# A change to a kernel

A Trainium2 kernel in raw Bass. Each change is traced through the code before it is run; then its result is given, and at the end why.

## The inputs

From the reference program:

~~~python
D_MODEL = 1024
BATCH = 1
SEQ = 256
DEPTH = 2
RET_HEADS = 4
RET_DK = 128
RET_DV = 256
RET_QK = RET_HEADS * RET_DK
RET_V = RET_HEADS * RET_DV
RET_CHUNK = 128
ROPE_BASE = 10000.0
SB_HEADS = 8
SB_DH = 64
SB_W = SB_HEADS * SB_DH
SB_BLOCK = 128
FF = ((8 * D_MODEL + 3 * 256 - 1) // (3 * 256)) * 256
NORM_EPS = 1e-6
IN_SPLITS = (RET_QK, RET_QK, RET_V, RET_V, SB_W, SB_W, SB_W, D_MODEL, D_MODEL)
IN_COLS = sum(IN_SPLITS)
HEAD_DIM = 64
MLA_HEADS = 8
MLA_Q_RANK = 256
MLA_KV_RANK = 128
MLA_NOPE = 64
MLA_ROPE = 32
MLA_V = 64
DSA_HEADS = 4
IDX_HEADS = 8
IDX_DIM = 32
DSA_TOPK_MAX = 256
DIL_CONFIGS = ((128, 1), (512, 4), (2048, 16))
DIL_HEADS = 4
MIX_WIDTH = (MLA_HEADS + DSA_HEADS + DIL_HEADS) * HEAD_DIM
ROPE_THETA = 500000.0
ROT_HEAD_DIMS = HEAD_DIM // 4
ROT_IDX_DIMS = IDX_DIM // 4
Q_BLOCK = 128
N_GROUPS = 4
EXPERTS_PER_GROUP = 8
TOP_K_IN_GROUP = 2
EXPERT_HIDDEN = 256
DEEPNORM_ALPHA = (2.0 * DEPTH) ** 0.25
DEEPNORM_BETA = (8.0 * DEPTH) ** -0.25
def setup_inputs(seed=0):
    out = dict(first_inputs(seed))
    for name, value in second_inputs(seed + 1).items():
        if name != "x":
            out[name + "_2"] = value
    return out
def setup_inputs(seed=0):
    import zlib
    import numpy as np
    out = dict(_drawn_inputs(seed))
    spreads = {}
    factors = {'mla_q_norm_2': 8.0,
     'mla_kv_norm_2': 7.293,
     'router_group_b_2': 7.055,
     'router_expert_b_2': 6.209}
    for name, (base, spread) in spreads.items():
        noise = np.random.default_rng([zlib.crc32(name.encode()), seed]).standard_normal(out[name].shape)
        drawn = base * np.exp(spread * noise) if base else spread * noise
        out[name] = __import__('jax').numpy.asarray(drawn.astype(out[name].dtype))
    for name, factor in factors.items():
        out[name] = (out[name] * factor).astype(out[name].dtype)
    return out
~~~

## The kernel

This version passes the check below. Parts that the changes do not touch are left out, as marked.

~~~python
from contextlib import ExitStack
import concourse.bass as bass
import numpy as np
from concourse import mybir
F32 = mybir.dt.float32
F32R = mybir.dt.float32r
BF16 = mybir.dt.bfloat16
I32 = mybir.dt.int32
U32 = mybir.dt.uint32
ALU = mybir.AluOpType
ACT = mybir.ActivationFunctionType
AX_X = mybir.AxisListType.X
P = 128
LAYERS = 2
SEQ = 256
TT = SEQ // P
D = 1024
KT = D // P
BANKS = 8
RING = 6
HIGH = 3
EXPERT_SLOTS = 12
KINDS = ("gate", "up", "down")
UNIT = 2048
EPS = 1e-6
# ... lines 26 to 28 left out
FF = 2816
PAIRS = FF // (2 * P)
# ... lines 31 to 34 left out
TRI = SEQ + P
HM, NOPE, ROPE, VM = 8, 64, 32, 64
QR, KVR = 256, 128
HD = 64
HI, DI = 8, 32
HX = 4
# ... lines 41 to 61 left out
    def __init__(self, seq, after=None):
        self.start = {} if after is None else {r: after.end(r) for r in set(after.start) | set(after.per)}
        self.per, self.place = {}, {}
        for key, r in seq:
# ... lines 66 to 71 left out
    def before(self, key, layer, more=0):
# ... lines 73 to 78 left out
    def __init__(self, sem, per, start=0):
        self.sem, self.per, self.start = sem, per, start
    def at(self, layer, k):
        return layer * self.per + (self.start + k)
# ... lines 83 to 143 left out
    order = ["C", "A", "B", "q0", "q1", "uq", "ukv", "k0", "k1", "v0", "v1"]
# ... lines 145 to 155 left out
    half = DK // 2
# ... lines 157 to 163 left out
        for j0, i0, n, at in ((0, 0, SEQ, 0), (P, P, P, SEQ)):
# ... lines 165 to 168 left out
    for _, half in ROT.values():
# ... lines 170 to 187 left out
def build(nc, src, out, debug=None):
    banks = mixer_banks()
    units = mixer_units()
# ... lines 191 to 193 left out
    with ctx:
        def sb(name, shape, dt=F32):
            return ctx.enter_context(nc.sbuf_tensor(name, shape, dt))
        def sem(name):
            return ctx.enter_context(nc.semaphore(name))
        def signal(name, per, start=0):
            return Signal(sem(name), per, start)
# ... lines 201 to 209 left out
        def split(view, of_twins=None):
            for name, first, n, of in of_twins or twins:
                reach = sum((count - 1) * step for step, count in [list(d) for d in view.ap][1:])
                if name == view.tensor.name and first <= view.offset and view.offset + reach < first + n:
                    return bass.AP(of, view.offset - first, [[n, P]] + [list(d) for d in view.ap][1:])
            assert view.tensor.dtype == F32R
            return view
        ring, at = sb_split("ring", [P, RING, UNIT])
        twin(ring, at, 0, RING * UNIT)
        ident = sb("ident", [P, P])
        suffix = sb("suffix", [P, P])
        ones = sb("ones", [P, P])
        minus_half = sb("minus_half", [P, 4])
        lstat = sb("lstat", [P, 3, 4])
        H = sb("H", [P, TT, D])
        xn, at = sb_split("xn", [P, TT, D])
        twin(xn, at, 0, TT * D)
        T8, at = sb_split("T8", [P, KT, SEQ])
        twin(T8, at, 0, KT * SEQ)
        T8low = xn.rearrange("p t (k n) -> p (t k) n", n=SEQ)
        high, at = sb_split("high", [P, HIGH, UNIT])
        twin(high, at, 0, HIGH * UNIT)
        gains = sb("gains", [P, 2, KT])
        stat = sb("stat", [P, 8])
# ... lines 234 to 265 left out
        gfinal = carve(D)
# ... lines 267 to 280 left out
        rg = carve(TT, D)
        gr = carve(TT, D)
        gs = carve(TT, D)
# ... lines 284 to 294 left out
        guT = retT[:, 4:8, :]
        guTlow = retTlow[:, 0:4, :]
# ... lines 297 to 302 left out
        before = carve(P)
# ... lines 304 to 381 left out
        filled = [sem(f"filled{b}") for b in range(BANKS)]
        landed = [sem(f"landed{s}") for s in range(EXPERT_SLOTS)]
        unit_read = signal("unit_read", len(CHUNKS) + 3 + 1 + 3 + 2 * PAIRS - 1)
        high_done = signal("high_done", len(units.place))
        low_done = signal("low_done", len(units.place))
# ... lines 387 to 403 stand in the diff
        rotated = signal("rotated", 4)
# ... lines 405 to 429 left out
        ret_gated = signal("ret_gated", 2)
        rT_act = signal("rT_act", 4)
        rT_dve = signal("rT_dve", 4)
        ret_out = signal("ret_out", 4)
        sb_gated = signal("sb_gated", 4)
        merged = signal("merged", 4)
        mT_act = signal("mT_act", 4)
        mT_dve = signal("mT_dve", 4)
        g_silu = signal("g_silu", 2 * PAIRS)
        gu_mul = signal("gu_mul", 2 * PAIRS)
        gu_high = signal("gu_high", 2 * PAIRS)
        gu_done = signal("gu_done", 2 * PAIRS)
# ... lines 442 to 446 left out
        x_ready = signal("x_ready", 4, TT)
# ... lines 448 to 519 left out
        def bank_of(key):
            return ps[:, banks[key], :]
# ... lines 522 to 524 left out
        for kp in range(4):
# ... lines 526 to 549 left out
        for kp in range(4):
# ... lines 551 to 583 left out
        order = list(units.place)
# ... lines 585 to 590 left out
        units_per_step = order.index(("gate", 4)) - order.index(("gate", 2))
        def released(key, l, step=0):
            if key in said_at:
                return unit_read.sem, unit_read.at(l, said_at[key]) + step * said_per_step
            name, u = key
            fill = {"up": ("gu", 2 * u + 1), "down": ("ffn", 3), "w_ret_o": ("ret", 3), "w_sb_o": ("sb", 3),
                    "w_out": ("wo", 3)}.get(name, (name, 1))
            return filled[banks[fill]], banks.before(fill, l) + 1 + step
# ... lines 599 to 605 left out
        def released2(key, l):
            name = key[0]
            if name in KINDS:
                fill = ("gu", 0, key[2]) if name != "down" else ("yg", 0, key[2], 1)
                return filled[banks2[fill]], in_pass(fill, l, key[1]) + 1
            if key in said2_at:
                return unit_read2.sem, unit_read2.at(l, said2_at[key])
            fill = {"uq": ("uq", 3), "ukv": ("ukv", 3), "w_o_2": ("wo", 3)}.get(name, (name, 1))
# ... lines 614 to 624 stand in the diff
            nc.vector.wait_ge(high_done.sem, high_done.at(l, n + 1) + step * units_per_step)
            slot = ring[:, units[order[n]], :]
            nc.vector.tensor_tensor(split(slot), slot, split(high[:, n % HIGH, :]),
                                    ALU.subtract).then_inc(low_done.sem, 1)
        def high_part2(n, l):
            key = split2[n]
            nc.scalar.wait_ge(landed[units2[key]], (units2.before(key, l) + 1) * 16)
# ... lines 632 to 635 left out
        def low_part2(n, l):
            nc.vector.wait_ge(high2_done.sem, high2_done.at(l, n + 1))
            slot = ring[:, units2[split2[n]], 0:used(split2[n])]
            nc.vector.tensor_tensor(split(slot), slot, split(high[:, n % HIGH, 0:used(split2[n])]),
                                    ALU.subtract).then_inc(low2_done.sem, 1)
        def product3(acc, stationary, moving, start, stop, of=split):
            (sh, sl), (mh, ml) = [tuple(of(a) for a in pair) for pair in (stationary, moving)]
            nc.tensor.matmul(acc, sh, mh, start=start, stop=False)
            nc.tensor.matmul(acc, sh, ml, start=False, stop=False)
            return nc.tensor.matmul(acc, sl, mh, start=False, stop=stop)
# ... lines 646 to 656 left out
        def _(sp_):
            col = dict(CHUNKS)
            def source(key, l):
# ... lines 660 to 663 left out
                if name in ("gate", "up"):
                    w = src["w_gate_up"].rearrange("l (p k) n -> (l p) k n", k=KT)
                    first = (name == "up") * FF
# ... lines 667 to 677 left out
            def wait_released(key, l):
                sp_.wait_ge(*released(key, l))
            def on_all(row):
                return row.rearrange("(a d) -> a d", a=1).to_broadcast([P, row.shape[0]])
            table_small = [(freq[:, 0, :], src["c_freq"]), (freq[:, 1, :], src["c_sign"]),
# ... lines 683 to 689 stand in the diff
                    sp_.wait_ge(nT_dve.sem, nT_dve.at(l, 0))
# ... lines 691 to 698 stand in the diff
                    if l == 0 and n == RING:
                        for to, of in table_small:
                            sp_.dma_start(to, of, allow_slow_non_contiguous=True).then_inc(first_in, 16)
                    slot = units[key]
                    if n >= RING:
                        wait_released(order[n - RING], l)
# ... lines 705 to 738 left out
            def into2(key, width=None):
                name = key[0]
                if name in KINDS:
                    slot = expert_slots(name, key[2], key[3])
                    slot = slot if name == "down" else slot[:, KINDS.index(name), :]
                else:
                    slot = ring[:, units2[key], :]
# ... lines 746 to 755 left out
            for l in range(LAYERS):
                for n, key in enumerate(dense):
                    slot = units2[key]
# ... lines 759 to 811 left out
            sp_.wait_ge(x_ready.sem, x_ready.at(LAYERS, 0))
            sp_.dma_start(out.rearrange("b (t p) d -> (b p) t d", p=P), H[:]).then_inc(out_done, 16)
            sp_.wait_ge(out_done, 16)
        @block.tensor
        def _(pe):
            def claim(key, l, more=0):
                old = held_before(banks, key)
                if old is not None:
# ... lines 820 to 828 stand in the diff
                return T8[:, k, cols], T8low[:, k, cols]
            def keep_running(acc, n):
                for _ in range(n):
                    nc.tensor.matmul(acc, ones[:].bitcast(BF16)[:, 0:P],
                                     ones[:].bitcast(BF16).unsqueeze(1).to_broadcast([P, 2, 2 * P]),
# ... lines 834 to 843 stand in the diff
                                          start=(u == 0 and k == 0), stop=(u == 1 and k == 3))
                        if u == 1:
                            mm.then_inc(filled[banks[(c, t)]], 1)
                    if u == 0:
                        mm.then_inc(unit_read.sem, 1)
            def project_turned(c, l):
                for u in range(2):
                    w = weights((c, u), l)
                    for b in range(2):
                        acc = claim((c, b), l) if u == 0 else bank_of((c, b))
                        for j in range(2):
                            cols = slice((2 * b + j) * P, (2 * b + j + 1) * P)
# ... lines 856 to 858 left out
                        if u == 1:
                            mm.then_inc(filled[banks[(c, b)]], 1)
                    if u == 0:
                        mm.then_inc(unit_read.sem, 1)
            def turn(key, a, b, l):
                acc = claim(key, l)
                for j, block_ in enumerate((a, b)):
                    for t in range(TT):
# ... lines 867 to 875 stand in the diff
                    turn((name, b), lambda t: qk[:, which, t, 2 * b * P:(2 * b + 1) * P],
                         lambda t: qk[:, which, t, (2 * b + 1) * P:(2 * b + 2) * P], l)
            def triangle(key, kt_, qt_, l):
                acc = claim(key, l)
                nc.tensor.matmul(acc[:, 0:SEQ], kt_[:, 0:P], qt_, start=True, stop=True)
                nc.tensor.matmul(acc[:, SEQ:TRI], kt_[:, P:SEQ], qt_[:, P:SEQ], start=True,
                                 stop=True).then_inc(filled[banks[key]], 1)
# ... lines 883 to 900 left out
            def retention_out(h, l):
# ... lines 902 to 906 left out
                nc.tensor.matmul(acc[:, DV:2 * DV], ST[:, h, SEQ:TRI], v[1], start=False,
                                 stop=True).then_inc(filled[banks[("ro", h)]], 1)
            def output_product(name, w_name, aT, n_units, l, ready, per_unit):
# ... lines 910 to 926 stand in the diff
                for name, at in (("gate", 0), ("up", SEQ)):
                    w = weights((name, p), l, step)
                    for j in range(2):
                        key = ("gu", 2 * p + j)
                        acc = claim(key, l, step * 4) if name == "gate" else bank_of(key)
                        for k in range(KT):
                            if first and name == "gate" and j == 0:
                                pe.wait_ge(nT_dve.sem, nT_dve.at(l, 8 + k + 1))
                            mm = product3(acc[:, at:at + SEQ], [a[:, k, j * P:(j + 1) * P] for a in w], X(k),
                                          start=(k == 0), stop=(k == KT - 1))
                        if name == "up":
                            mm.then_inc(filled[banks[key]], 1)
                    if name == "gate":
# ... lines 940 to 965 stand in the diff
                project_turned("sk", l)
# ... lines 967 to 995 left out
                for kp in range(4):
                    turn(("rT", kp), lambda t: retn[:, t, 2 * kp * P:(2 * kp + 1) * P],
# ... lines 998 to 1010 stand in the diff
                down(0, l, 0, begin=True)
                with pe.Fori(0, (PAIRS - 3) // 2) as it:
# ... lines 1013 to 1150 left out
            for l in range(LAYERS):
# ... lines 1152 to 1244 left out
                def moe_pass(pass_):
# ... lines 1246 to 1326 left out
                    first = pass_ == 0
# ... lines 1328 to 1375 left out
        def _(act):
            def content(key, l, more=0):
# ... lines 1378 to 1389 stand in the diff
                                             scale=gains[:, w, 2 * kp + j:2 * kp + j + 1]).then_inc(nT_act.sem, 1)
            def leave(key, l, to, signal_, scale=1.0):
                nc.scalar.activation(to, content(key, l), ACT.Copy, scale=scale).then_inc(signal_.sem, 1)
            def leave_high(key, l, to, signal_):
                nc.scalar.activation(split(to), content(key, l)[:, 0:to.shape[1]],
# ... lines 1395 to 1410 stand in the diff
                        leave((name, b), l, flat(to[:, 2 * b:2 * b + 2, :]), sqk_in, scale)
                    high_parts(*{"sq": (8, 9), "sk": (10, 11)}[name])
# ... lines 1413 to 1470 left out
                for t in range(TT):
                    nc.scalar.activation(gs[:, t, :], gs[:, t, :], ACT.Sigmoid).then_inc(gates.sem, 1)
                high_parts(29, 33)
                for kp in range(4):
# ... lines 1475 to 1482 stand in the diff
                        if i >= 4:
                            act.wait_ge(gu_mul.sem, gu_mul.at(l, i - 3) + step * 4)
                        nc.scalar.activation(silu_g[:, i % 4, :], acc[:, 0:SEQ], ACT.Silu).then_inc(g_silu.sem, 1)
                first = order.index(("gate", 2))
# ... lines 1487 to 1490 left out
                with act.Fori(0, (PAIRS - 3) // 2) as it:
                    for p in (2, 3):
                        for n in range(3):
                            high_part(first + 1 + 3 * (p - 2) + n, l, it)
# ... lines 1495 to 1500 stand in the diff
                return bank2(key)
            def leave2(key, l, to, signal_, rows=P, width=512, scale=1.0, at=0):
                acc = content2(key, l)[0:rows, at:at + width]
                nc.scalar.activation(to, acc, ACT.Copy, scale=scale).then_inc(signal_.sem, 1)
# ... lines 1505 to 1511 left out
            for l in range(LAYERS):
# ... lines 1513 to 1522 left out
                for n, (lo, hi) in enumerate(((0, 256), (256, 384))):
                    for t in range(TT):
                        nc.scalar.activation(relu[:, t, lo:hi], U[:, t, lo:hi], ACT.Square,
                                             accum_out=lstat[:, 0, 2 * n + t:2 * n + t + 1]).then_inc(latent_sq.sem, 1)
# ... lines 1527 to 1620 left out
                def more_passes(done):
                    with act.If(passes <= done):
                        skip_pass(PASSES - done)
                    with act.Else():
                        moe_pass(done)
                        if done + 1 < PASSES:
                            more_passes(done + 1)
                more_passes(1)
        @block.vector
        def _(dve):
# ... lines 1631 to 1652 stand in the diff
                                                       op1=ALU.subtract).then_inc(nT_dve.sem, 1)
            def leave_low(key, l, to, high_, high_signal, k, signal_):
                dve.wait_ge(high_signal.sem, high_signal.at(l, k))
                nc.vector.tensor_tensor(split(to), content(key, l)[:, 0:to.shape[1]], split(high_),
                                        ALU.subtract).then_inc(signal_.sem, 1)
            def leave(key, l, to, signal_):
                nc.vector.tensor_copy(to, content(key, l)).then_inc(signal_.sem, 1)
# ... lines 1660 to 1672 left out
                                        ALU.mult).then_inc(rotated.sem, 1)
            def flat(a):
# ... lines 1675 to 1683 stand in the diff
                c1 = 6.28125
                c2 = float(np.float32(np.round((two_pi - c1) * 2 ** 20) / 2 ** 20))
# ... lines 1686 to 1705 left out
            def signs():
                dve.wait_ge(table_done, 3)
                for t in range(TT):
                    nc.vector.tensor_tensor(rotation[1][:, t, :], rotation[1][:, t, :], freq[:, 1, :],
                                            ALU.mult).then_inc(table_step, 1)
                dve.wait_ge(table_step, N_ANGLES + TT)
            for l in range(LAYERS):
                def low_parts(first, last):
# ... lines 1714 to 1721 stand in the diff
                for which, name in enumerate(("rq", "rk")):
                    low_parts(*((3, 3), (4, 5))[which])
# ... lines 1724 to 1735 left out
                for h in range(HS + 1):
# ... lines 1737 to 1741 left out
                    if h >= 1:
                        g = h - 1
                        dve.wait_ge(ln_done.sem, ln_done.at(l, g + 1))
                        nc.vector.scalar_tensor_tensor(out=sp[:, g, :], in0=z[:, g, :], scalar=0.0,
                                                       in1=lnt[:, g % 2, :], op0=ALU.max,
                                                       op1=ALU.add).then_inc(sp_done.sem, 1)
                    if h == 3:
                        low_part(14, l)
                    if h == 6:
# ... lines 1751 to 1756 stand in the diff
                    if h < HR:
                        acc = content(("ro", h), l)
# ... lines 1759 to 1802 left out
                for i in range(4):
                    t, cols = i // 2, slice(i % 2 * 512, (i % 2 + 1) * 512)
                    nc.vector.tensor_tensor(xn[:, t, cols], content(("ret", i), l), gr[:, t, cols],
                                            ALU.mult).then_inc(ret_out.sem, 1)
                low_parts(32, 33)
                for i in range(4):
# ... lines 1809 to 1835 stand in the diff
                            dve.wait_ge(gu_done.sem, gu_done.at(l, i - 3) + step * 4)
                        dve.wait_ge(g_silu.sem, g_silu.at(l, i + 1) + step * 4)
                        nc.vector.tensor_tensor(gu_full[:, i % 4, :], bank_of(("gu", i))[:, SEQ:2 * SEQ],
                                                silu_g[:, i % 4, :], ALU.mult).then_inc(gu_mul.sem, 1)
                first = order.index(("gate", 2))
# ... lines 1841 to 1844 left out
                with dve.Fori(0, (PAIRS - 3) // 2) as it:
                    for p in (2, 3):
                        for n in range(3):
                            low_part(first + 1 + 3 * (p - 2) + n, l, it)
# ... lines 1849 to 1860 stand in the diff
            def leave2(key, l, to, signal_, rows=P, width=512):
                nc.vector.tensor_copy(to, content2(key, l)[0:rows, 0:width]).then_inc(signal_.sem, 1)
# ... lines 1863 to 1875 left out
            for l in range(LAYERS):
# ... lines 1877 to 1926 left out
                for h in range(HI):
# ... lines 1928 to 1930 left out
                    for t, (lo, hi) in enumerate(((0, P), (P, TRI))):
# ... lines 1932 to 1934 left out
                        else:
                            last = nc.vector.scalar_tensor_tensor(out=score[:, lo:hi], in0=relu[:, h % 2, lo:hi],
# ... lines 1937 to 2074 left out
                for t in range(TT):
                    last = nc.vector.scalar_tensor_tensor(
# ... lines 2077 to 2087 left out
                def make_picks(four, pass_):
                    dve.wait_ge(rank_ready.sem, rank_ready.at(l, 1) + pass_)
                    for t in range(TT):
                        last = nc.vector.scalar_tensor_tensor(
# ... lines 2092 to 2114 left out
                def moe_pass(pass_):
# ... lines 2116 to 2145 left out
                    for d in range(DUOS):
# ... lines 2147 to 2158 left out
                        for half in range(2):
                            cols = slice(half * 512, (half + 1) * 512)
# ... lines 2161 to 2167 left out
                    for i in range(4):
                        t, cols = i // 2, slice(i % 2 * 512, (i % 2 + 1) * 512)
# ... lines 2170 to 2187 left out
                def more_passes(done):
# ... lines 2189 to 2191 left out
                    with dve.Else():
                        moe_pass(done)
                        if done + 1 < PASSES:
                            more_passes(done + 1)
                        else:
                            second_norm(PASSES)
                more_passes(1)
# ... lines 2199 to 2206 stand in the diff
                nc.gpsimd.affine_select(out=blocks, in_=blocks, pattern=[[0, 2], [1, P]], compare_op=ALU.is_gt,
                                        fill=0.0, base=0, channel_multiplier=-1).then_inc(signal_.sem, 1)
            pool.wait_ge(const_set, 1)
            inverse_rms(0, 0)
            for l in range(LAYERS):
# ... lines 2212 to 2219 left out
                for h in range(HR):
# ... lines 2221 to 2223 left out
                    nc.gpsimd.tensor_tensor(rstd[:, h, :], rstd[:, h, :], minus_half[:, 0:2],
                                            ALU.pow).then_inc(head_rstd.sem, 1)
                for h in range(HS):
                    causal(h, w_exp, w_masked, l)
                for i in (0, 2):
                    t, cols = i // 2, slice(i % 2 * 512, (i % 2 + 1) * 512)
                    pool.wait_ge(ret_out.sem, ret_out.at(l, i + 1))
                    pool.wait_ge(sb_gated.sem, sb_gated.at(l, i + 1))
                    nc.gpsimd.tensor_tensor(xn[:, t, cols], xn[:, t, cols], gs[:, t, cols],
                                            ALU.add).then_inc(merged.sem, 1)
                inverse_rms(l, 1)
                def split_product(i, step):
                    if i >= 4:
                        pool.wait_ge(unit_read.sem, unit_read.at(l, said_at["down", (i - 4) // 2])
                                     + step * said_per_step)
                    wait_apart(pool, gu_mul.sem, gu_mul.at(l, i + 1) + step * 4)
                    nc.gpsimd.tensor_copy(split(guT[:, i % 4, :]), gu_full[:, i % 4, :]).then_inc(gu_high.sem, 1)
                    pool.wait_ge(gu_high.sem, gu_high.at(l, i + 1) + step * 4)
                    nc.gpsimd.tensor_tensor(split(guTlow[:, i % 4, :]), gu_full[:, i % 4, :], split(guT[:, i % 4, :]),
                                            ALU.subtract).then_inc(gu_done.sem, 1)
# ... lines 2244 to 2308 left out
    src = {name: nc.dram_tensor(f"in_{name}", a.shape, mybir.dt.from_np(a.dtype), kind="ExternalInput").ap()
           for name, a in arrays.items()}
# ... lines 2311 to 2314 left out
~~~

## The check

Each version is built for the chip and then run in the instruction-level simulator with its race detector on. The run must end, and the outputs must be finite and agree with the reference within bounds. A version can fail by a data race, a semaphore race, a deadlock, NaN or inf, wrong values, a read of memory that it has not written, or a refusal by the build. The simulator fills memory that was never written with NaN and refuses most reads of bytes that still belong to an earlier tile.

## Change 1, to the kernel above

~~~diff
--- before.py
+++ after.py
@@ -387,17 +387,19 @@
         first_in = sem("first_in")
         ident_in = sem("ident_in")
         const_in = sem("const_in")
-        x_in = sem("x_in")
+        x_in = [sem(f"x_in{t}") for t in range(TT)]
+        first_high = sem("first_high")
+        first_low = sem("first_low")
         out_done = sem("out_done")
         const_set = sem("const_set")
         dve_step = sem("dve_step")
         act_step = sem("act_step")
         pool_step = sem("pool_step")
-        h_added = signal("h_added", 8, 3)
-        sumsq = signal("sumsq", 4)
+        h_added = signal("h_added", 8, 4)
+        sumsq = signal("sumsq", 8)
         gains_in = signal("gains_in", 32)
-        meansq = signal("meansq", 2)
-        rms = signal("rms", 2)
+        first_half = signal("first_half", 4)
+        rms = signal("rms", 4)
         xn_done = signal("xn_done", 4)
         nT_act = signal("nT_act", 16)
         nT_dve = signal("nT_dve", 16)
@@ -614,11 +616,25 @@
             return filled[banks2[fill]], banks2.before(fill, l) + 1
         def used(key):
             return 4 * COL2[key[0]][1] if key[0] in COL2 else UNIT
+        def first_high_part():
+            nc.scalar.wait_ge(landed[units[order[0]]], 16)
+            for n, done in enumerate((first_high, high_done.sem)):
+                cols = slice(n * UNIT // 2, (n + 1) * UNIT // 2)
+                nc.scalar.activation(split(high[:, 0, cols]), ring[:, units[order[0]], cols],
+                                     ACT.Copy).then_inc(done, 1)
+        def first_low_part():
+            for n, (ready, done) in enumerate(((first_high, first_low), (high_done.sem, low_done.sem))):
+                cols = slice(n * UNIT // 2, (n + 1) * UNIT // 2)
+                nc.vector.wait_ge(ready, 1)
+                slot = ring[:, units[order[0]], cols]
+                nc.vector.tensor_tensor(split(slot), slot, split(high[:, 0, cols]), ALU.subtract).then_inc(done, 1)
         def high_part(n, l, step=0):
             key = order[n]
             nc.scalar.wait_ge(landed[units[key]], (units.before(key, l) + 1 + step) * 16)
             if n >= HIGH:
                 nc.scalar.wait_ge(*released(order[n - HIGH], l, step))
+            elif l > 0:
+                nc.scalar.wait_ge(*released(order[n - HIGH], l - 1))
             nc.scalar.activation(split(high[:, n % HIGH, :]), ring[:, units[key], :],
                                  ACT.Copy).then_inc(high_done.sem, 1)
         def low_part(n, l, step=0):
@@ -683,7 +699,10 @@
                            (pos_i[:], src["positions_2"].rearrange("b (t p) -> p (b t)", p=P))]
             small = [(rope1, src["c_rope"]), (decay, src["c_decay"]), (suffix[:], src["c_suffix"]),
                      (gfinal, on_all(src["norm_final"]))]
-            sp_.dma_start(H[:], src["x"].rearrange("b (t p) d -> (b p) t d", p=P)).then_inc(x_in, 16)
+            for t in range(TT):
+                sp_.dma_start(H[:, t, :], src["x"].rearrange("b (t p) d -> (b p) t d", p=P)[:, t, :]).then_inc(x_in[t], 16)
+                if t == 0:
+                    sp_.dma_start(ident[:], src["c_ident"]).then_inc(ident_in, 16)
             for l in range(LAYERS):
                 if l > 0:
                     sp_.wait_ge(nT_act.sem, nT_act.at(l, 0))
@@ -691,8 +710,6 @@
                 for w, g in enumerate(("norm_mix", "norm_ffn")):
                     sp_.dma_start(gains[:, w, :], src[g][l].rearrange("(p k) -> p k", k=KT)).then_inc(gains_in.sem, 16)
                 for n, key in enumerate(order):
-                    if l == 0 and n == 1:
-                        sp_.dma_start(ident[:], src["c_ident"]).then_inc(ident_in, 16)
                     if l == 0 and n == 3:
                         for to, of in small:
                             sp_.dma_start(to, of, allow_slow_non_contiguous=True).then_inc(const_in, 16)
@@ -820,9 +837,12 @@
                     signal_, k = bank_read[old]
                     pe.wait_ge(signal_.sem, signal_.at(l, k) + more)
                 return bank_of(key)
-            def weights(key, l, step=0):
+            def weights(key, l, step=0, in_halves=False):
                 n = order.index(key)
-                pe.wait_ge(low_done.sem, low_done.at(l, n + 1) + step * units_per_step)
+                if in_halves:
+                    pe.wait_ge(first_low, 1)
+                else:
+                    pe.wait_ge(low_done.sem, low_done.at(l, n + 1) + step * units_per_step)
                 k = 8 if key[0] in ("gate", "up") else 4 if key[0] in dict(CHUNKS) else 2
                 return [a.rearrange("p (k n) -> p k n", k=k) for a in (high[:, n % HIGH, :], ring[:, units[key], :])]
             def X(k, cols=slice(None)):
@@ -834,10 +854,13 @@
                                      start=True, stop=True)
             def project(c, l, piece=None):
                 for u in range(2):
-                    w = weights((c, u), l)
+                    in_halves = piece is not None and l == 0 and u == 0
+                    w = weights((c, u), l, in_halves=in_halves)
                     for t in range(TT):
                         acc = claim((c, t), l) if u == 0 else bank_of((c, t))
                         for k in range(4):
+                            if in_halves and t == 0 and k == 2:
+                                pe.wait_ge(low_done.sem, 1)
                             if piece is not None and t == 0:
                                 pe.wait_ge(nT_dve.sem, nT_dve.at(l, piece + 4 * u + k + 1))
                             mm = product3(acc, X(4 * u + k, slice(t * P, (t + 1) * P)), [a[:, k, :] for a in w],
@@ -867,9 +890,14 @@
                         mm = nc.tensor.transpose(acc[:, j * SEQ + t * P:j * SEQ + (t + 1) * P], block_(t), ident[:])
                 mm.then_inc(filled[banks[key]], 1)
             def turn_norm(name, l, k0):
-                pe.wait_ge(xn_done.sem, xn_done.at(l, k0 + 2))
-                for kp in range(4):
-                    turn((name, kp), lambda t: xn[:, t, 2 * kp::8], lambda t: xn[:, t, 2 * kp + 1::8], l)
+                for t in range(TT):
+                    pe.wait_ge(xn_done.sem, xn_done.at(l, k0 + t + 1))
+                    for k in range(KT):
+                        acc = claim((name, k // 2), l) if t == 0 and k % 2 == 0 else bank_of((name, k // 2))
+                        mm = nc.tensor.transpose(acc[:, k % 2 * SEQ + t * P:k % 2 * SEQ + (t + 1) * P],
+                                                 xn[:, t, k::8], ident[:])
+                        if t == TT - 1 and k % 2 == 1:
+                            mm.then_inc(filled[banks[(name, k // 2)]], 1)
             def turn_heads(name, which, l):
                 pe.wait_ge(roped.sem, roped.at(l, 2 * which + 2))
                 for b in range(2):
@@ -910,17 +938,18 @@
                 for u in range(n_units):
                     w = weights((w_name, u), l)
                     pe.wait_ge(ready.sem, ready.at(l, per_unit * (u + 1)))
-                    for j in range(2):
-                        for i in range(4):
-                            t, half = divmod(i, 2)
-                            if u == 0 and j == 0:
-                                claim((name, i), l)
-                            last = u == n_units - 1 and j == 1
-                            mm = product3(bank_of((name, i)), [a[:, 2 * u + j, t * P:(t + 1) * P] for a in aT],
-                                          [a[:, j, half * 512:(half + 1) * 512] for a in w],
-                                          start=(u == 0 and j == 0), stop=last)
-                            if last:
-                                mm.then_inc(filled[banks[(name, i)]], 1)
+                    by_j = [(j, i) for j in range(2) for i in range(4)]
+                    by_bank = [(j, i) for i in range(4) for j in range(2)]
+                    for j, i in by_bank if u == n_units - 1 else by_j:
+                        t, half = divmod(i, 2)
+                        if u == 0 and j == 0:
+                            claim((name, i), l)
+                        last = u == n_units - 1 and j == 1
+                        mm = product3(bank_of((name, i)), [a[:, 2 * u + j, t * P:(t + 1) * P] for a in aT],
+                                      [a[:, j, half * 512:(half + 1) * 512] for a in w],
+                                      start=(u == 0 and j == 0), stop=last)
+                        if last:
+                            mm.then_inc(filled[banks[(name, i)]], 1)
                     if u < n_units - 1:
                         mm.then_inc(unit_read.sem, 1)
             def gate_up(p, l, step, first=False):
@@ -940,26 +969,32 @@
                         mm.then_inc(unit_read.sem, 1)
             def down(p, l, step, begin=False, end=False):
                 w = weights(("down", p), l, step)
-                for j in range(2):
+                by_j = [(j, i) for j in range(2) for i in range(4)]
+                by_bank = [(j, i) for i in range(4) for j in range(2)]
+                for j, i in by_bank if end else by_j:
                     tile = 2 * p + j
-                    pe.wait_ge(gu_done.sem, gu_done.at(l, tile + 1) + step * 4)
-                    for i in range(4):
-                        t, half = divmod(i, 2)
-                        if begin and j == 0:
-                            claim(("ffn", i), l)
-                        mm = product3(bank_of(("ffn", i)),
-                                      [a[:, tile % 4, t * P:(t + 1) * P] for a in (guT, guTlow)],
-                                      [a[:, j, half * 512:(half + 1) * 512] for a in w],
-                                      start=(begin and j == 0), stop=(end and j == 1))
-                        if end and j == 1:
-                            mm.then_inc(filled[banks[("ffn", i)]], 1)
+                    if i == 0:
+                        pe.wait_ge(gu_done.sem, gu_done.at(l, tile + 1) + step * 4)
+                    t, half = divmod(i, 2)
+                    if begin and j == 0:
+                        claim(("ffn", i), l)
+                    mm = product3(bank_of(("ffn", i)),
+                                  [a[:, tile % 4, t * P:(t + 1) * P] for a in (guT, guTlow)],
+                                  [a[:, j, half * 512:(half + 1) * 512] for a in w],
+                                  start=(begin and j == 0), stop=(end and j == 1))
+                    if end and j == 1:
+                        mm.then_inc(filled[banks[("ffn", i)]], 1)
                 if not end:
                     mm.then_inc(unit_read.sem, 1)
-            pe.wait_ge(ident_in, 16)
             pe.wait_ge(const_set, 1)
             for l in range(LAYERS):
-                keep_running(bank_of(("gu", 2 * PAIRS - 1)), 18)
+                keep_running(bank_of(("gu", 2 * PAIRS - 1)), 18 if l == 0 else 6)
+                if l == 0:
+                    pe.wait_ge(ident_in, 16)
+                pe.wait_ge(h_added.sem, h_added.at(l, 0))
                 turn_norm("nT", l, 0)
+                if l == 0:
+                    keep_running(bank_of(("gu", 2 * PAIRS - 1)), 6)
                 project("rq", l, piece=0)
                 project("rk", l)
                 project_turned("sq", l)
@@ -998,13 +1033,18 @@
                          lambda t: retn[:, t, (2 * kp + 1) * P:(2 * kp + 2) * P], l)
                 output_product("ret", "w_ret_o", (retT, retTlow), 4, l, rT_dve, 1)
                 output_product("sb", "w_sb_o", (sbT, sbTlow), 2, l, sbT_in, 2)
-                keep_running(claim(("mT", 0), l), 10)
-                pe.wait_ge(merged.sem, merged.at(l, 4))
-                for kp in range(4):
-                    turn(("mT", kp), lambda t: xn[:, t, 2 * kp * P:(2 * kp + 1) * P],
-                         lambda t: xn[:, t, (2 * kp + 1) * P:(2 * kp + 2) * P], l)
+                for t in range(TT):
+                    pe.wait_ge(merged.sem, merged.at(l, 2 * t + 2))
+                    for k in range(KT):
+                        acc = claim(("mT", k // 2), l) if t == 0 and k % 2 == 0 else bank_of(("mT", k // 2))
+                        mm = nc.tensor.transpose(acc[:, k % 2 * SEQ + t * P:k % 2 * SEQ + (t + 1) * P],
+                                                 xn[:, t, k * P:(k + 1) * P], ident[:])
+                        if t == TT - 1 and k % 2 == 1:
+                            mm.then_inc(filled[banks[("mT", k // 2)]], 1)
+                    if t == 0:
+                        keep_running(bank_of(("sb", 0)), 3)
                 output_product("wo", "w_out", (T8, T8low), 4, l, mT_dve, 1)
-                keep_running(bank_of(("mT", 3)), 16)
+                keep_running(bank_of(("mT", 3)), 6)
                 turn_norm("nT2", l, 2)
                 gate_up(0, l, 0, first=True)
                 gate_up(1, l, 0)
@@ -1378,12 +1418,13 @@
                 act.wait_ge(filled[banks[key]], banks.before(key, l, more) + 1)
                 return bank_of(key)
             def square_sums(l, k0):
-                for t in range(TT):
-                    act.wait_ge(h_added.sem, h_added.at(l, 2 * k0 - 2 + 2 * t))
-                    nc.scalar.activation(xn[:, t, :], H[:, t, :], ACT.Square,
-                                         accum_out=stat[:, t:t + 1]).then_inc(sumsq.sem, 1)
-            def norm_turned(name, l, w):
-                for kp in range(4):
+                for i in range(4):
+                    t, cols = i // 2, slice(i % 2 * 512, (i % 2 + 1) * 512)
+                    act.wait_ge(h_added.sem, h_added.at(l, 2 * k0 - 3 + i))
+                    nc.scalar.activation(rg[:, t, cols], H[:, t, cols], ACT.Square, scale=D ** -0.5,
+                                         accum_out=stat[:, i:i + 1]).then_inc(sumsq.sem, 1)
+            def norm_turned(name, l, w, first=0, last=3):
+                for kp in range(first, last + 1):
                     acc = content((name, kp), l)
                     for j in range(2):
                         nc.scalar.activation(split(T8[:, 2 * kp + j, :]), acc[:, j * SEQ:(j + 1) * SEQ], ACT.Copy,
@@ -1395,16 +1436,19 @@
                                      ACT.Copy).then_inc(signal_.sem, 1)
             def flat(a):
                 return a.rearrange("p a n -> p (a n)")
-            act.wait_ge(x_in, 16)
             square_sums(0, 0)
             for l in range(LAYERS):
                 def high_parts(first, last):
                     for n in range(first, last + 1):
                         high_part(n, l)
                 act.sem_clear(act_step)
-                high_parts(0, 1)
                 act.wait_ge(gains_in.sem, gains_in.at(l, 32))
-                norm_turned("nT", l, 0)
+                norm_turned("nT", l, 0, 0, 0)
+                if l == 0:
+                    first_high_part()
+                norm_turned("nT", l, 0, 1, 3)
+                if l == 0:
+                    high_parts(1, 1)
                 high_parts(2, 7)
                 for name, to, scale in (("sq", sqT, DS ** -0.5), ("sk", skT, 1.0)):
                     for b in range(2):
@@ -1475,8 +1519,8 @@
                     leave_high(("mT", kp), l, flat(T8[:, 2 * kp:2 * kp + 2, :]), mT_act)
                 high_parts(34, 37)
                 square_sums(l, 2)
+                norm_turned("nT2", l, 1)
                 high_parts(38, 38)
-                norm_turned("nT2", l, 1)
                 def gate(p, step):
                     for i in (2 * p, 2 * p + 1):
                         acc = content(("gu", i), l, step)
@@ -1495,6 +1539,9 @@
                         gate(p, it)
                 high_parts(len(order) - 3, len(order) - 1)
                 gate(PAIRS - 1, 0)
+                if l + 1 < LAYERS:
+                    high_part(0, l + 1)
+                    high_part(1, l + 1)
                 square_sums(l + 1, 0)
             def content2(key, l):
                 act.wait_ge(filled[banks2[key]], banks2.before(key, l) + 1)
@@ -1631,22 +1678,25 @@
             def content(key, l, more=0):
                 dve.wait_ge(filled[banks[key]], banks.before(key, l, more) + 1)
                 return bank_of(key)
-            def normalise(l, k0):
-                dve.wait_ge(sumsq.sem, sumsq.at(l, k0 + 2))
-                nc.vector.tensor_scalar(stat[:, 2:4], stat[:, 0:2], 1.0 / D, EPS, ALU.mult,
-                                        ALU.add).then_inc(meansq.sem, 1)
-                dve.wait_ge(rms.sem, rms.at(l, k0 // 2 + 1))
-                for t in range(TT):
-                    nc.vector.tensor_scalar(xn[:, t, :], H[:, t, :], stat[:, 4 + t:5 + t], None,
-                                            ALU.mult).then_inc(xn_done.sem, 1)
+            def normalise(l, n, t):
+                dve.wait_ge(rms.sem, rms.at(l, 2 * n + t + 1))
+                nc.vector.tensor_scalar(xn[:, t, :], H[:, t, :], stat[:, 6 + t:7 + t], None,
+                                        ALU.mult).then_inc(xn_done.sem, 1)
+            def add_half(name, i, l):
+                t, cols = i // 2, slice(i % 2 * 512, (i % 2 + 1) * 512)
+                nc.vector.tensor_tensor(H[:, t, cols], content((name, i), l), H[:, t, cols],
+                                        ALU.add).then_inc(h_added.sem, 1)
+            def add_to_h(name, l):
+                for i in range(4):
+                    add_half(name, i, l)
             def norm_turned(name, l, w):
-                content((name, 3), l)
                 for kp in range(4):
+                    if kp == 2:
+                        content((name, 3), l)
                     acc = content((name, kp), l)
                     for j in range(2):
                         k = 2 * kp + j
-                        if j == 0:
-                            dve.wait_ge(nT_act.sem, nT_act.at(l, 8 * w + k + 2))
+                        dve.wait_ge(nT_act.sem, nT_act.at(l, 8 * w + k + 1))
                         nc.vector.scalar_tensor_tensor(out=split(T8low[:, k, :]),
                                                        in0=acc[:, j * SEQ:(j + 1) * SEQ],
                                                        scalar=gains[:, w, k:k + 1], in1=split(T8[:, k, :]), op0=ALU.mult,
@@ -1675,9 +1725,11 @@
                 return a.rearrange("p a n -> p (a n)")
             nc.vector.memset(ones[:], 1.0)
             nc.vector.memset(minus_half[:], -0.5).then_inc(const_set, 1)
-            dve.wait_ge(x_in, 16)
-            dve.sem_inc(h_added.sem, 3)
-            normalise(0, 0)
+            for t in range(TT):
+                dve.wait_ge(x_in[t], 16)
+                dve.sem_inc(h_added.sem, 2)
+            for t in range(TT):
+                normalise(0, 0, t)
             def angles():
                 dve.wait_ge(first_in, N_FIRST * 16)
                 two_pi = 2 * np.pi
@@ -1714,8 +1766,9 @@
                     for n in range(first, last + 1):
                         low_part(n, l)
                 dve.sem_clear(dve_step)
-                low_parts(0, 0)
                 dve.wait_ge(gains_in.sem, gains_in.at(l, 32))
+                if l == 0:
+                    first_low_part()
                 norm_turned("nT", l, 0)
                 low_parts(1, 2)
                 dve.wait_ge(const_in, N_CONST * 16)
@@ -1751,6 +1804,8 @@
                         low_part(15, l)
                 for t in range(TT):
                     leave(("rg0", t), l, rg[:, t, 0:512], rg_in)
+                if l == 0:
+                    signs()
                 low_parts(16, 17)
                 steps = 0
                 for h in range(HR + 1):
@@ -1809,27 +1864,22 @@
                     t, cols = i // 2, slice(i % 2 * 512, (i % 2 + 1) * 512)
                     nc.vector.tensor_tensor(gs[:, t, cols], content(("sb", i), l), gs[:, t, cols],
                                             ALU.mult).then_inc(sb_gated.sem, 1)
-                for t in range(TT):
-                    dve.wait_ge(ret_out.sem, ret_out.at(l, 2 * t + 2))
-                    dve.wait_ge(sb_gated.sem, sb_gated.at(l, 2 * t + 2))
-                    nc.vector.tensor_tensor(xn[:, t, 512:D], xn[:, t, 512:D], gs[:, t, 512:D],
-                                            ALU.add).then_inc(merged.sem, 1)
-                content(("mT", 3), l)
+                    if i % 2 == 1:
+                        dve.wait_ge(ret_out.sem, ret_out.at(l, i + 1))
+                        dve.wait_ge(sb_gated.sem, sb_gated.at(l, i + 1))
+                        nc.vector.tensor_tensor(xn[:, t, cols], xn[:, t, cols], gs[:, t, cols],
+                                                ALU.add).then_inc(merged.sem, 1)
                 for kp in range(4):
+                    if kp == 2:
+                        content(("mT", 3), l)
                     leave_low(("mT", kp), l, flat(T8low[:, 2 * kp:2 * kp + 2, :]),
                               flat(T8[:, 2 * kp:2 * kp + 2, :]), mT_act, kp + 1, mT_dve)
-                low_parts(34, 37)
-                if l == 0:
-                    signs()
-                def add_to_h(name):
-                    for i in range(4):
-                        t, cols = i // 2, slice(i % 2 * 512, (i % 2 + 1) * 512)
-                        nc.vector.tensor_tensor(H[:, t, cols], content((name, i), l), H[:, t, cols],
-                                                ALU.add).then_inc(h_added.sem, 1)
-                add_to_h("wo")
-                normalise(l, 2)
+                low_parts(34, 36)
+                add_to_h("wo", l)
+                normalise(l, 1, 0)
+                normalise(l, 1, 1)
                 norm_turned("nT2", l, 1)
-                low_parts(38, 38)
+                low_parts(37, 38)
                 def gate_times_up(p, step):
                     for i in (2 * p, 2 * p + 1):
                         if i >= 4:
@@ -1849,12 +1899,19 @@
                         gate_times_up(p, it)
                 low_parts(len(order) - 3, len(order) - 1)
                 gate_times_up(PAIRS - 1, 0)
-                add_to_h("ffn")
-                dve.wait_ge(h_added.sem, h_added.at(l + 1, 0))
-                normalise(l + 1, 0)
-            dve.wait_ge(xn_done.sem, xn_done.at(LAYERS, 2))
+                if l + 1 < LAYERS:
+                    low_part(0, l + 1)
+                add_to_h("ffn", l)
+                if l + 1 < LAYERS:
+                    normalise(l + 1, 0, 0)
+                    normalise(l + 1, 0, 1)
+            def last_norm(t):
+                dve.wait_ge(rms.sem, rms.at(LAYERS, t + 1))
+                nc.vector.scalar_tensor_tensor(out=H[:, t, :], in0=H[:, t, :], scalar=stat[:, 6 + t:7 + t],
+                                               in1=gfinal, op0=ALU.mult, op1=ALU.mult).then_inc(x_ready.sem, 1)
+            dve.wait_ge(h_added.sem, h_added.at(LAYERS, 0))
             for t in range(TT):
-                nc.vector.tensor_tensor(H[:, t, :], xn[:, t, :], gfinal, ALU.mult).then_inc(x_ready.sem, 1)
+                last_norm(t)
             def content2(key, l):
                 dve.wait_ge(filled[banks2[key]], banks2.before(key, l) + 1)
                 return bank2(key)
@@ -2199,8 +2256,14 @@
         @block.gpsimd
         def _(pool):
             def inverse_rms(l, n):
-                pool.wait_ge(meansq.sem, meansq.at(l, n + 1))
-                nc.gpsimd.tensor_tensor(stat[:, 4:6], stat[:, 2:4], minus_half[:, 0:2], ALU.pow).then_inc(rms.sem, 1)
+                for t in range(TT):
+                    pool.wait_ge(sumsq.sem, sumsq.at(l, 4 * n + 2 * t + 1))
+                    nc.gpsimd.tensor_scalar(stat[:, 4 + t:5 + t], stat[:, 2 * t:2 * t + 1], EPS, None,
+                                            ALU.add).then_inc(first_half.sem, 1)
+                    pool.wait_ge(sumsq.sem, sumsq.at(l, 4 * n + 2 * t + 2))
+                    pool.wait_ge(first_half.sem, first_half.at(l, 2 * n + t + 1))
+                    nc.gpsimd.tensor_scalar(stat[:, 6 + t:7 + t], stat[:, 4 + t:5 + t], stat[:, 2 * t + 1:2 * t + 2],
+                                            -0.5, ALU.add, ALU.pow).then_inc(rms.sem, 1)
             def causal(h, wait, signal_, l):
                 wait_apart(pool, wait.sem, wait.at(l, h + 1))
                 blocks = sp[:, h, :].rearrange("p (a n) -> p a n", n=P)[:, 0:3:2, :]
~~~

### Trace

1. Hunks in order.
   - Semaphores: `x_in` becomes a list; `first_high` and `first_low` are new; `h_added` starts at 4; `sumsq` is 8 per layer; `rms` and `first_half` are 4.
   - `first_high_part`/`first_low_part` split unit 0 into halves. `high_part` gets a previous-layer wait.
   - SP: H loads per t, `ident` earlier.
   - PE: `weights(in_halves)`, a per-t `turn_norm`, by-bank last units, per-t merged turning on `merged.at(l, 2 * t + 2)`, and new `keep_running` counts.
   - ACT: squares by half into `rg`; units 0 and 1 of the next layer early.
   - DVE: per-t `normalise`, earlier T8low writes, the merge moved into the sb loop, `signs()` moved, `last_norm`.
   - Pool: `inverse_rms` in two instructions per t.

2. Is the h_added numbering right? At the start DVE adds 2 after each `x_in[t]`, giving 2 then 4. `square_sums(0, 0)` waits at(0, -3+i) = 1, 2, 3, 4, so t=1 needs `x_in[1]`. For `k0=2` it waits 8l+5+i, the counts of the four wo adds. For `square_sums(l+1, 0)` it waits 8l+9+i, the ffn adds. The final DVE wait at(2, 0) = 20 = 4+16. All agree.

3. The norm chain. ACT gives four `sumsq` per norm and Pool waits 4n+2t+1 and 4n+2t+2. Pool writes `stat[:, 4+t]`, waits its own `first_half` at 2n+t+1, then writes `stat[:, 6+t]`. Scale D^-0.5 inside Square gives half mean squares; adding them plus EPS, to the power -0.5, is correct. DVE waits `rms` 2n+t+1. ACT's next write of `stat` waits for `h_added` from DVE adds behind those `rms` waits. Operands are SBUF, legal for Pool; whether `pow` is accepted as a second op there, the Trainium skill does not say.

4. Do squares into `rg` collide? Next DVE write, `leave(("rg0", t), ...)`, follows `normalise(l, 0, 1)`, behind `rms` and so behind all four squares. Carve aliases with later buffers are left out.

5. T8low is xn: k=0..3 lie in xn t=0, k=4..7 in t=1. Can DVE write k=0..3 while transposes still read? `content((name, 0))` is incremented by the t=1, k=1 transpose, after all eight t=0 reads. The Trainium skill's TensorE page says MATMULs start and complete in program order, so xn t=0 is free. For kp=2 the line `content((name, 3), l)` waits for the last transpose. The mT version has the same form.

6. By-bank last unit. For wo, u=3 reads T8low k=6, 7 in xn t=1. `add_to_h` waits all four banks before `normalise(l, 1, 0)`. The starts and stops per bank stay j=0 then j=1. For ffn, `end` waits tiles 20 and 21 at i=0, before either is used.

7. Unit 0 halves. Columns 0:1024 are k=0, 1 of 512 each; PE waits `first_low` 1, then `low_done` 1 before k=2. ACT increments `first_high` once and `high_done` once, so `high_done` stays one per unit. DVE mirrors this. ACT needs only the nT bank 0 before `first_high_part`, so no cycle.

8. Does `released(order[n - HIGH], l - 1)` name the same high slot? There are 6656 columns of projections, 13 chunks of 512, 26 units; 4+2+4 output units; 33 FFN units: 69 = 3*23. Index 66 has slot 0 and index 67 slot 1, the slots for n=0 and 1. Part 0 of the next layer waits for PE's read of index 66, and DVE's `low_part(0, l + 1)` waits only for that ACT step. PE's last tiles were already multiplied by `gate_times_up(PAIRS - 1, 0)`. No cycle appears in the printed lines.

9. FFN entry: DVE now does low 34..36, adds wo, norms, then 37. Index 36 is gate 0, 37 is up 0. PE's gate needs 36 and the norm; up needs 37. This order can run.

10. `keep_running` on `("gu", 21)` after `turn_norm` in layer 0 needs a bank apart from nT's four; `("sb", 0)` needs one apart from mT's. The assignment in `mixer_banks` is left out, so neither is decided. `signs()` now waits `table_done` 3 earlier; ACT's increments are also left out.

11. The merged turning. Increments of `merged` per layer: Pool for i=0 and i=2 (unchanged loop `for i in (0, 2)`), writing xn[:, 0, 0:512] and xn[:, 1, 0:512]; DVE for i=1 and i=3, writing the other halves. The old PE wait was `merged.at(l, 4)`, all four. The new wait for t=0 is at(l, 2) = 4l+2. Must those two be Pool i=0 and DVE i=1?

12. Try Pool i=0 and i=2: Pool i=2 waits `sb_gated` at 3, which DVE issues after its i=1 merge, so that pairing brings DVE's half first. Now try DVE i=1 and i=3. DVE after i=1 does the gate of i=2, the gate of i=3, then waits `ret_out` 4 and `sb_gated` 4, both its own increments, and merges. No printed wait there names `merged` or any Pool signal. Pool i=0 waits `ret_out` 1 and `sb_gated` 1 and may still be running. In layer 0 the values can go 0, 1 (DVE i=1), 2 (DVE i=3) with Pool i=0 unfinished.

13. PE then passes the wait at 2 and transposes xn[:, 0, 0:128] onward while Pool still adds into xn[:, 0, 0:512]. Does something else hold PE? The claims of mT wait for old bank readers, not Pool's merge. Earlier PE products wait on `sbT_in` and `rT_dve`, not on it either. The bank claims could at most wait for DVE reads. So the wait is met by differing increments from two unordered engines. The t=1 wait, at 4, is sound.

14. The end: `last_norm` reads H and `stat[:, 6+t]` after `rms` at 8+t+1, with the squares of that t finished, and writes H in place; `x_ready` still gets TT increments. Sound.

15. Weighing. Layout, halves and counts close. The `merged` wait at 2 does not: it exists on every schedule as a threshold that Pool i=0 or DVE i=3 can supply. The data race on xn is its consequence on a late Pool; the semaphore fault should be reported first. Undecided banks rank lower. The forecast is a semaphore race at the wait for t=0 in layer 0.

Verdict before the run: it fails with a semaphore race (chance of passing: 16 in 100).

### Result

The version was refused by the build.

~~~text
AssertionError: tensor_scalar on nc.gpsimd: op0=add and op1=pow must each be one of bypass, add, subtract, mult, max, min, is_equal, is_gt, is_ge, is_le, is_lt, the Pool engine's TENSOR_SCALAR op set (neuron-cc: NCC_IXCG966 "Instruction engine check failed (Pool)"; a bit-vector op pair is a Vector-engine-only form there, NCC_IBIR766). not_equal and the bit-vector ops run on nc.vector.tensor_scalar; divide, pow, mod and abs_max on neither engine's tensor_scalar
  line 2375, in kernel: build(nc, src, out)
  line 2256, in build: @block.gpsimd
  line 2273, in _: inverse_rms(0, 0)
  line 2265, in inverse_rms: nc.gpsimd.tensor_scalar(stat[:, 6 + t:7 + t], stat[:, 4 + t:5 + t], stat[:, 2 * t + 1:2 * t + 2],
~~~

## Trying a fix

The message refuses op1=pow: Pool's `tensor_scalar` set lacks it. Its line 2265 is the second instruction of `inverse_rms`, reached from `inverse_rms(0, 0)` at 2273. The change set this off by replacing `tensor_tensor(..., ALU.pow)`. Step 3 left it open. A repair must add the second half, wait, then raise by `tensor_tensor` against `minus_half`; that form passed before and keeps the per-t halves. `first_half` then rises twice per t, eight times per layer.

The build stopped before steps 11 to 13's fault could show: PE's wait at 4l+2 can be met by DVE's i=1 and i=3 without Pool's i=0. DVE's i=3 merge must wait for `merged` at 2. Pool's i=2 already follows both counted increments, through its own queue and `sb_gated` 3.

~~~diff
--- before.py
+++ after.py
@@ -399,5 +399,5 @@
         sumsq = signal("sumsq", 8)
         gains_in = signal("gains_in", 32)
-        first_half = signal("first_half", 4)
+        first_half = signal("first_half", 8)
         rms = signal("rms", 4)
         xn_done = signal("xn_done", 4)
@@ -1868,4 +1868,6 @@
                         dve.wait_ge(ret_out.sem, ret_out.at(l, i + 1))
                         dve.wait_ge(sb_gated.sem, sb_gated.at(l, i + 1))
+                        if i == 3:
+                            dve.wait_ge(merged.sem, merged.at(l, 2))
                         nc.vector.tensor_tensor(xn[:, t, cols], xn[:, t, cols], gs[:, t, cols],
                                                 ALU.add).then_inc(merged.sem, 1)
@@ -2262,7 +2264,10 @@
                                             ALU.add).then_inc(first_half.sem, 1)
                     pool.wait_ge(sumsq.sem, sumsq.at(l, 4 * n + 2 * t + 2))
-                    pool.wait_ge(first_half.sem, first_half.at(l, 2 * n + t + 1))
-                    nc.gpsimd.tensor_scalar(stat[:, 6 + t:7 + t], stat[:, 4 + t:5 + t], stat[:, 2 * t + 1:2 * t + 2],
-                                            -0.5, ALU.add, ALU.pow).then_inc(rms.sem, 1)
+                    pool.wait_ge(first_half.sem, first_half.at(l, 4 * n + 2 * t + 1))
+                    nc.gpsimd.tensor_tensor(stat[:, 4 + t:5 + t], stat[:, 4 + t:5 + t], stat[:, 2 * t + 1:2 * t + 2],
+                                            ALU.add).then_inc(first_half.sem, 1)
+                    pool.wait_ge(first_half.sem, first_half.at(l, 4 * n + 2 * t + 2))
+                    nc.gpsimd.tensor_tensor(stat[:, 6 + t:7 + t], stat[:, 4 + t:5 + t], minus_half[:, 0:1],
+                                            ALU.pow).then_inc(rms.sem, 1)
             def causal(h, wait, signal_, l):
                 wait_apart(pool, wait.sem, wait.at(l, h + 1))
~~~

Both `tensor_tensor` forms use ordinary SBUF operands, and each Pool step waits for the one before it; counts 4n+2t+1 and 4n+2t+2 match eight increments per layer. The DVE wait cannot close a cycle, since Pool's i=0 merge needs only `ret_out` 1 and `sb_gated` 1, already issued. What remains is the left-out bank table, the carving of `rg` and the earlier `signs()`, any of which may hide another fault. A pass is somewhat more likely than not. Chance of passing: 62 in 100.

The patched version failed with a data race.

~~~text
PsumBankConflict: PSUM bank conflict (core 0): DVE READ(ps) and the earlier Activation READ(ps) both use PSUM bank 1, partitions 0-31, and nothing orders them: the earlier instruction is Activation instruction #10 and engine DVE is only synchronized with Activation instructions through #9. Two engines may not access one 2048-byte PSUM bank within the same 32-partition quadrant at the same time, reads included and whether or not their bytes overlap (here partitions 0-127 on Activation and 0-127 on DVE): the bank is one single-ported RAM per partition and the hardware does not arbitrate. On trn2 the NEFF runs to completion and NRT reports TRAINIUM_NC_ERROR_TYPE_PSUM_COLLISION (NRT_EXEC_COMPLETED_WITH_ERR, code 1004), a colliding read can return corrupted data and a colliding Activation or DVE write is mostly dropped; measured for every pairing of a PE write, an Activation read or write and a DVE read or write in one block, clean across quadrants and across banks. Order the two with a semaphore wait, or put them on different banks. (neuron-cc's scheduler fences such pairs, in a pass con
~~~

### A second try, on top of the first

The run shows the refusal gone; a second fault that it hid now appears. The message, whose end is cut off, pairs a DVE read with Activation's read #10 in PSUM bank 1, partitions 0-127 on each, while DVE is synchronized only through #9. Likely these are the two `norm_turned`. ACT reads one bank twice, for j=0 and j=1, raising `nT_act` each time. The change replaced DVE's wait for k+2 at j=0 by k+1 at each j, so DVE's j=0 read starts after ACT's first read, with ACT's second still unordered. Disjoint columns do not help. A repair must wait at j=0 for both ACT reads of the bank. The printed mT copies and `gate_times_up` already wait for ACT's only read.

~~~diff
--- before.py
+++ after.py
@@ -1697,5 +1697,6 @@
                     for j in range(2):
                         k = 2 * kp + j
-                        dve.wait_ge(nT_act.sem, nT_act.at(l, 8 * w + k + 1))
+                        if j == 0:
+                            dve.wait_ge(nT_act.sem, nT_act.at(l, 8 * w + k + 2))
                         nc.vector.scalar_tensor_tensor(out=split(T8low[:, k, :]),
                                                        in0=acc[:, j * SEQ:(j + 1) * SEQ],
~~~

At j=0, k is 2*kp, so k+2 counts both ACT reads of that bank, for nT and nT2 alike. No cycle arises: ACT issues both reads of bank 0 before `first_high_part`, and none of its reads waits for DVE's low write. The early T8low writes per bank stay. Still open are the left-out bank table behind the `keep_running` targets, the earlier `signs()` and the carving of `rg`; a further hidden fault there is the main risk. Chance of passing: 66 in 100.

The patched version passed the check.

The pass confirms the `k + 2` wait at j=0: it cures the bank conflict by ordering exactly the two ACT reads of each bank. It gives up DVE's overlap with ACT's second read. The `merged` wait was not tested alone, nor was the version run on a chip; it also holds DVE's i=3 merge, whose bytes are separate, behind Pool's i=0. A separate signal for each t would also do, so the first try's "must wait" is too strict. "needs only `ret_out` 1" omits Pool's queue: `causal` runs first.

## Why change 1 failed

The message of the first run sets the first rule: Pool's `tensor_scalar` takes a fixed set of ops, and both slots must keep to it. The old lines were protected because they applied `pow` in a Pool `tensor_tensor`, which the build accepts. The Trainium skill's PSUM page gives the second rule: two engines may not access one bank and quadrant at once, two reads included. DVE's old wait, for both ACT reads, protected that.

On a chip. The build refuses this version, so no program exists and nothing reaches a chip.

The trace in hindsight. Step 3 fell short: the operands are legal, as it says, but it left `pow` as a second op untested. The printed code held a strong hint. The line that the diff removes and the unchanged `rstd` line both apply `ALU.pow` by `tensor_tensor` against a tile of -0.5, where an immediate would have been simpler. The op set itself is stated in the message.

Step 15 ranked a race in a run above a refusal, although the build comes first.

Step 5 weighed only the T8low bytes in `xn`. It did not ask who else reads the PSUM bank once DVE starts after one ACT read, and the second run stopped there. The removed `if j == 0:` with `k + 2` was the printed clue.

The fault of steps 11 to 13 stands on the printed lines, but no run shows it, because the first try patched it together with the refusal. `merged` can reach 2 by Pool i=0 and DVE i=1, or by DVE i=1 and DVE i=3. In the patched version DVE's i=3 increment follows its own wait for 2, so it is ordered after the two that count. The counts in steps 2, 5, 6 and 8 hold on recount.

To carry over. When a change puts Pool work into `tensor_scalar`, check each of its two ops against the Pool op set for that instruction; `pow` accepted in a Pool `tensor_tensor` does not make it legal in `tensor_scalar`, and the message bars it from the Vector engine's `tensor_scalar` too. When a wait on PSUM work is lowered, check that every access by another engine to that bank and quadrant, read or write, is still ordered, whatever columns it takes.
